# A change to a kernel

A Trainium2 kernel in raw Bass. Each change is traced through the code before it is run; then its result is given, and at the end why.

## The inputs

From the reference program:

~~~python
D_MODEL = 2048
BATCH = 1
SEQ = 256
DEPTH = 1
D_RNN = 2048
RNN_BLOCKS = 16
RNN_BLOCK_W = D_RNN // RNN_BLOCKS
CONV_W = 4
LRU_C = 8.0
HEAD_DIM = 128
HEADS_PER_GROUP = 8
DILATED_GROUPS = ((128, 1), (512, 4), (2048, 16))
N_GROUPS = len(DILATED_GROUPS)
N_ATTN_HEADS = N_GROUPS * HEADS_PER_GROUP
D_QKV = N_ATTN_HEADS * HEAD_DIM
D_ATTN_OUT = HEADS_PER_GROUP * HEAD_DIM
ATTN_BLOCK = 128
ROPE_THETA = 500000.0
ROT_DIM = HEAD_DIM // 4
NORM_EPS = 1e-6
SPLIT_SIZES = (D_RNN, D_RNN, D_QKV, D_QKV, D_QKV, D_ATTN_OUT, D_MODEL, D_MODEL)
D_IN_TOTAL = 2 * D_RNN + 3 * D_QKV + D_ATTN_OUT + 2 * D_MODEL
DEPTH_2 = 2
CHUNK = 64
Q_BLOCK = 128
EPS = 1e-6
N_BRANCH = 3
BRANCH_WIDTH = D_MODEL // 2
A_NOPE = 128
A_ROPE = 64
A_V = 128
A_HEADS = BRANCH_WIDTH // A_V
A_Q_RANK = D_MODEL // 4
A_KV_RANK = D_MODEL // 8
A_ROPE_THETA = 10000.0
B_DK = 64
B_DV = 128
B_HEADS = BRANCH_WIDTH // B_DV
B_ROT = B_DK // 4
B_ROPE_THETA = 500000.0
C_DH = 128
C_LEFT_CHUNKS = 8
def setup_inputs(seed=0):
    out = dict(first_inputs(seed))
    for name, value in second_inputs(seed + 1).items():
        if name != "x":
            out[name + "_2"] = value
    return out
def setup_inputs(seed=0):
    import zlib
    import numpy as np
    out = dict(_drawn_inputs(seed))
    spreads = {}
    factors = {'b_rg': 8.0,
     'b_ig': 8.0,
     'ln_post_g': 3.62,
     'g_pre_2': 6.128,
     'a_g_cq_2': 8.0,
     'a_g_ckv_2': 8.0,
     'a_g_q_2': 8.0,
     'a_g_k_2': 8.0,
     'b_g_q_2': 8.0,
     'b_g_k_2': 8.0,
     'b_lam_2': 3.01,
     'b_g_sub_2': 8.0,
     'c_g_q_2': 8.0,
     'c_g_k_2': 8.0,
     'c_rel_bias_2': 6.784}
    for name, (base, spread) in spreads.items():
        noise = np.random.default_rng([zlib.crc32(name.encode()), seed]).standard_normal(out[name].shape)
        drawn = base * np.exp(spread * noise) if base else spread * noise
        out[name] = jnp.asarray(drawn.astype(out[name].dtype))
    for name, factor in factors.items():
        out[name] = (out[name] * factor).astype(out[name].dtype)
    return out
~~~

## The kernel

This version passes the check below. Parts that the changes do not touch are left out, as marked.

~~~python
from contextlib import ExitStack
import numpy as np
import concourse.bass as bass
from concourse import mybir
F32 = mybir.dt.float32
F32R = mybir.dt.float32r
ALU = mybir.AluOpType
ACT = mybir.ActivationFunctionType
AX = mybir.AxisListType
P = 128
S = 256
D = 2048
NT = D // P
UC = 2048
CH = 256
NCH = D // CH
# ... lines 17 to 20 left out
RNN_X, RNN_G, QKV, D_QKV = 0, 2048, 4096, 3072
# ... lines 22 to 25 left out
A_CQ, A_CKV, A_KR, A_Z = 0, 512, 768, 832
# ... lines 27 to 32 left out
V_PRE, V_CW, V_CB, V_BR, V_BI, V_LAM, V_POST, N_V1 = 0, 16, 80, 96, 112, 128, 144, 160
W_PRE, W_CQ, W_CKV, W_AQN, W_AQR, W_AKN, W_AKR = 0, 16, 20, 22, 23, 24, 25
# ... lines 35 to 41 left out
        first, _, last = word[len(what):].partition("-")
# ... lines 43 to 71 left out
U_RX, U_RG, U_GR, U_YR, U_P1 = 0, 16, 32, 48, 64
C_RX, C_RG, C_GR, C_YR, C_P1 = 0, 8, 16, 24, 32
U_YA = U_P1 + PAIRS * units("1")
C_YA = C_P1 + PAIRS * CHUNKS["1"]
U_WO, C_WO = U_YA + 8, C_YA + 8
U_L, C_L = U_WO + 16, C_WO + 8
# ... lines 78 to 84 left out
        LU[_n], LC[_n] = LU_BR[_k] + 8, LC_BR[_k] + 8
LU_WO, LC_WO = LU_BR["C"] + 8, LC_BR["C"] + 8
LU_N, LC_N = LU_WO + 16, LC_WO + 8
# ... lines 88 to 94 stand in the diff
        self.eng, self.sem, self.base, self.n = eng, sem, 0, 0
    def done(self, ins):
        ins.then_inc(self.sem, 1)
        self.n += 1
        self.eng.wait_ge(self.sem, self.base + self.n)
# ... lines 100 to 107 left out
def build(nc, xT, w_in, w_gate, w_rnn, w_att, w_o, w_in2, w_uq, w_ukv, w_br, w_out2,
          vec1, vec2, blam, consts, tabs, bias_c, outT):
    ctx = ExitStack()
    with ctx:
        def sb(name, cols, dt=F32):
            return ctx.enter_context(nc.sbuf_tensor(name, [P, cols], dt))
        def sem(name):
            return ctx.enter_context(nc.semaphore(name))
        raw = sb("raw", 2 * UC)
# ... lines 117 to 125 left out
        v1 = sb("v1", N_V1)
# ... lines 127 to 131 left out
        hl4 = hl[:, :].rearrange("p (s h n) -> p s h n", s=2, h=2)
        h3 = hT[:, :].rearrange("p (t n) -> p t n", n=512)
        u3 = uT[:, :].rearrange("p (t n) -> p t n", n=512)
        x3 = xres[:, :].rearrange("p (t n) -> p t n", n=S)
        m3 = mix[:, :].rearrange("p (t n) -> p t n", n=S)
        g3 = gat[:, :].rearrange("p (t n) -> p t n", n=S)
# ... lines 138 to 140 left out
        quarters = [slice(4 * q, 4 * q + 4) for q in range(4)]
# ... lines 142 to 152 left out
        sq_sum, sq_new, scale = nt3[:, 0:2, :], nt3[:, 2:4, :], nt3[:, 8, :]
# ... lines 154 to 165 left out
        raw_landed = [[sem(f"raw_landed{j}{h}") for h in range(2)] for j in range(2)]
        x_landed = [sem(f"x_landed{q}") for q in range(4)]
        vec_landed, cst_landed, tab_landed, rw_landed, lam_landed, out_stored = (
            sem(n) for n in ("vec_landed", "cst_landed", "tab_landed", "rw_landed", "lam_landed", "out_stored"))
        hi_done, lo_done, half_done = sem("hi_done"), sem("lo_done"), sem("half_done")
        corr_copied, evac_done = sem("corr_copied"), sem("evac_done")
        bank_done, bank_copied, bank_stored = sem("bank_done"), sem("bank_copied"), sem("bank_stored")
# ... lines 173 to 180 stand in the diff
        sp_exp, sp_done, sp_y = sem("sp_exp"), sem("sp_done"), sem("sp_y")
        g_sig = sem("g_sig")
        z_sig, sq_hi, sq_ready, ones_ready, norm_done, r_ready, normed, rot_done, qk_ready = (
            sem(n) for n in ("z_sig", "sq_hi", "sq_ready", "ones_ready", "norm_done", "r_ready", "normed", "rot_done", "qk_ready"))
        scores_done, max_ready, exp_done, probs_ready, tr_done, pt_ready, pv_done = (
            sem(n) for n in ("scores_done", "max_ready", "exp_done", "probs_ready", "tr_done", "pt_ready",
                             "pv_done"))
        o_ready, o_hi, u_ready = sem("o_ready"), sem("o_hi"), sem("u_ready")
# ... lines 189 to 195 left out
        block = ctx.enter_context(nc.Block())
# ... lines 197 to 242 left out
        def _(sp):
            def load(u, j, src, n=UC, apart=None, halves=(0, 1)):
                k, half = src.shape[0] // (2 * P), src.shape[0] // 2
                for h in halves:
                    sp.wait_ge(lo_done, 2 * u + h + 1)
                    a = j % 2 * UC + h * (apart or n // 2)
                    sp.dma_start(raw[:, a:a + n // 2].rearrange("p (k n) -> p k n", k=k),
                                 src[half * h:half * h + half, :].rearrange("(k p) n -> p k n", p=P))\
                        .then_inc(raw_landed[j % 2][h], 16)
            def wide(u, j, w, col, k0=0):
                load(u, j, w[bass.ds(k0, 1024), bass.ds(col, CH)])
            def product(w, col, u0, first=0, end=NCH):
# ... lines 255 to 260 stand in the diff
                        wide(u0 + 2 * i + j, j, w, (2 * i + j) * CH)
            def rnn_weights(h):
                if h:
                    sp.wait_ge(rc_mm, 8)
                for j in range(2):
                    sp.dma_start(x3[:, 8 + 4 * j:12 + 4 * j, :].rearrange("p t n -> p (t n)"),
# ... lines 267 to 278 stand in the diff
            rnn_weights(1)
            product(w_in, RNN_G, U_RG, 6)
            product(w_in, G_RNN, U_GR)
            product(w_rnn, 0, U_YR)
            sp.dma_start(tab[:, :], tabs[0]).then_inc(tab_landed, 16)
# ... lines 284 to 296 left out
            def layer_vectors(l):
                sp.wait_ge(u_ready, 2 * (PAIRS + 12 * l))
                sp.dma_start(v2[:, :], vec2[l * P:l * P + P, :]).then_inc(vec_landed, 16)
                sp.dma_start(nt3[:, 9, :], blam[l * P:l * P + P, :]).then_inc(lam_landed, 16)
            layer_vectors(0)
            product(w_o, 0, U_WO)
            for l in range(2):
                ul = U_L + l * LU_N
                def wide2(u, j, col, k0):
                    load(u, j, w_in2[bass.ds(l * D + k0, 1024), bass.ds(col, CH)])
# ... lines 307 to 312 stand in the diff
                                .rearrange("p h (k n) -> p h k n", n=P)
                            for h in range(2):
                                sp.wait_ge(lo_done, 2 * (ul + 2 * c + j) + h + 1)
                                for e, landed in enumerate((raw_landed[j][h], kr_landed[j][h])):
# ... lines 317 to 368 left out
        def _(pe):
            def mm(out, lhsT, rhs, start, stop):
                return nc.tensor.matmul(out, lhsT, rhs, start=start, stop=stop, skip_group_check=True)
            def split_view(j, n):
                return [hl4[:, j % 2, h, :].rearrange("p (k n) -> p k n", n=n) if UC % n == 0 else
                        hl4[:, j % 2, h, 0:UC // n * n].rearrange("p (k n) -> p k n", n=n) for h in range(2)]
            def feature_major(b, subs, wh, wl, op, ks, start, stop, base):
                for n, k in enumerate(ks):
                    for s in range(subs):
                        mm(pg3[:, b + s, :], wh[:, k - base, s * P:s * P + P], op[:, k, :], start and n == 0, False)
                    for s in range(subs):
                        ins = mm(pg3[:, b + s, S:], wl[:, k - base, s * P:s * P + P], op[:, k, 0:S], False,
                                 stop and n == len(ks) - 1)
                return ins
            def token_major(b, hiw, both, op, ks, start, stop, base):
                for n, k in enumerate(ks):
                    for s in range(2):
                        mm(pg3[:, b + s, :], op[:, k, s * P:s * P + P], both[:, k - base], start and n == 0, False)
                    for s in range(2):
                        ins = mm(pg3[:, b + s, S:], op[:, k, S + s * P:S + s * P + P], hiw[:, k - base], False,
                                 stop and n == len(ks) - 1)
                return ins
            def apart_view(j, n):
# ... lines 392 to 398 stand in the diff
                wh, wl = split_view(j, CH)
                if form == "r":
                    wh, wl = (w.rearrange("p h (k n) -> p h k n", n=P) for w in apart_view(j, 512))
                for h in halves:
                    pe.wait_ge(lo_done, 2 * u + h + 5)
                    if first and h == 0 and c is not None:
# ... lines 405 to 416 stand in the diff
                            ins = feature_major(b, subs, wh[:, h], wl[:, h], op, ks, begin, end, base + 4 * h)
                        elif form == "t":
                            ins = token_major(b, wh, both_view(j, CH), op, ks, begin, end, base)
                        else:
                            ins = feature_major(b, subs, wh, wl, op, ks, begin, end, base)
                    ins.then_inc(half_done, 1)
            def product(u0, c0, op, ready, by_bank=False):
                chunks = NCH // 2 - by_bank
                with pe.Fori(0, chunks) as i:
                    for j in range(2):
                        for k in range(2):
                            unit(u0 + 4 * i + 2 * j + k, k, c0 + 2 * i + j, j, op, k == 0, k == 1,
                                 ready=(lambda ks: ready(ks[0] // 4)) if j == 0 else None)
                if by_bank:
                    for c in (NCH - 2, NCH - 1):
                        unit(u0 + 2 * c, 0, c0 + c, c, op, True, False)
                        if c < NCH - 1:
                            unit(u0 + 2 * c + 1, 1, c0 + c, c, op, False, True)
                    last_unit_by_bank(u0 + 2 * NCH - 1, op)
            def last_unit_by_bank(u, op):
                wh, wl = split_view(1, CH)
                pe.wait_ge(lo_done, 2 * u + 6)
                for s in range(2):
                    col = slice(s * P, s * P + P)
# ... lines 441 to 446 left out
            def h_split(n):
                return lambda q: pe.wait_ge(h_ready, 4 * n + q + 1)
            def half_product(u0, c0, count):
                with pe.Fori(0, NCH // 2) as i:
                    for j in range(2):
                        unit(u0 + 2 * i + j, j, c0 + 2 * i + j, j, u3, True, True, form="k",
                             ready=lambda ks: pe.wait_ge(u_ready, count - 7 + ks[-1]))
            def post_sum():
# ... lines 455 to 457 left out
                for t in range(2):
                    pe.wait_ge(n_last, t + 1)
                    ins = nc.tensor.matmul(pa3[:, 3, 0:S], ones, sq_new[:, t, :], start=False, stop=t == 1)
                ins.then_inc(n_mean, 1)
# ... lines 462 to 469 stand in the diff
                for k in range(4):
                    t = 4 * (q % 2) + k
                    if q:
                        pe.wait_ge(rc_sig, 4 * q + k - 3)
                    for j in range(2):
                        w = xres[:, (8 + 4 * j) * S:(12 + 4 * j) * S]
# ... lines 476 to 489 stand in the diff
                for _, q in rec_pe[c]:
                    recurrence_gates(q)
            product(U_YR, C_YR, u3, lambda q: pe.wait_ge(ru_ready, 1 + q))
# ... lines 493 to 577 left out
            def pair(kind, l, p, u, c, bank=0):
# ... lines 579 to 583 left out
                for what, j in EVENTS[kind]:
# ... lines 585 to 601 left out
                    elif what in "uh":
                        n, halves = (j, (0, 1)) if what == "u" else (j // 2, (j % 2,))
# ... lines 604 to 634 left out
                pair("1", 0, p, U_P1 + p * units("1"), C_P1 + p * CHUNKS["1"])
            half_product(U_YA, C_YA, 2 * PAIRS)
            product(U_WO, C_WO, h3, lambda q: pe.wait_ge(mix_ready, 1 + q), by_bank=True)
# ... lines 638 to 644 stand in the diff
                            nc.tensor.matmul(pa3[:, 0, 0:S], ones, m3[:, 6 + t, :], start=t == 0, stop=t == 3)
                        for t in range(2):
                            nc.tensor.matmul(pa3[:, 0, S:], ones, m3[:, 10 + t, :], start=t == 0, stop=t == 1,
                                             skip_group_check=True)
                        nc.tensor.matmul(pa3[:, 1, 0:S], blk, m3[:, 12, :], start=True, stop=True).then_inc(a_sum, 1)
                    for j in range(2):
# ... lines 651 to 661 stand in the diff
                for kind in "ABC":
                    turns = 2 if kind == "A" else 1
                    with pe.Fori(0, PAIRS // turns) as i:
# ... lines 665 to 668 left out
                product(ul + LU_WO, cl_ + LC_WO, h3, lambda q: pe.wait_ge(mix_ready, 4 * l + 5 + q),
                        by_bank=l == 1)
        @block.scalar
        def _(act):
            steps = Steps(act, act_steps)
            def hi(u0, j, halves=(0, 1), n=UC // 2):
                landed = 8 * u0 + 16 * (j // 2 + 1)
                for h in halves:
                    if not (isinstance(u0, int) and u0 + j < 2):
                        act.wait_ge(half_done, 2 * (u0 + j) + h - 3)
                    act.wait_ge(raw_landed[j % 2][h], landed)
# ... lines 680 to 687 stand in the diff
                    .then_inc(corr_copied, 1 + skipped)
            def copy_corr_by_bank(u_last, c, n):
                act.wait_ge(bank_done, n + 1)
                act.wait_ge(evac_done, c + 1)
                nc.scalar.activation(cr[:, 1, 0, :], pg3[:, 2, S:], ACT.Copy).then_inc(bank_copied, 1)
                act.wait_ge(half_done, 2 * u_last + 2)
                nc.scalar.activation(cr[:, 1, 1, :], pg3[:, 3, S:], ACT.Copy).then_inc(corr_copied, 1)
            def product(u0, c0, gates=None):
                with act.Fori(0, NCH // 2) as i:
                    if gates is not None:
                        gate_sigmoid(i, c0, gates)
                    for j in range(2):
                        hi(u0 + 4 * i, 2 * j + 2)
                        copy_corr(u0 + 4 * i + 2 * j + 1, c0 + 2 * i + j, j)
                        hi(u0 + 4 * i, 2 * j + 3)
# ... lines 703 to 721 left out
            def squares(out, q):
                nc.scalar.activation(out[:, quarters[q], :], x3[:, quarters[q], :], ACT.Square).then_inc(n_sq, 1)
            def norm_scale(n):
                act.wait_ge(n_mean, n + 1)
                rsqrt(scale, pa3[:, 3, 0:S], 1.0 / D, n_rs)
            def split_h(n, src, parts):
                for q in parts:
                    act.wait_ge(n_val, 4 * n + q + 1)
                    nc.scalar.activation(h3[:, quarters[q], 0:S], src[:, quarters[q], :], ACT.Copy).then_inc(n_hi, 1)
            def gained(out, x, gain, tiles):
                for t in tiles:
                    ins = nc.scalar.activation(out[:, t, 0:S], x[:, t, :], ACT.Identity, scale=gain[:, t:t + 1])
                return ins
# ... lines 735 to 740 left out
            def recurrence(step, q):
# ... lines 742 to 780 left out
                elif step == "gs":
                    act.wait_ge(evac_done, C_RG + 2 * q + 2 + 2)
                    act.wait_ge(rc_scan, q // 2 + 2)
                    nc.scalar.activation(rec_gate[q], g3[:, quarters[q], :], ACT.Sigmoid).then_inc(rc_gs, 1)
                elif step == "split":
                    act.wait_ge(rc_val, q + 1)
# ... lines 787 to 807 stand in the diff
            for c in range(2 * NCH):
                hi(U_RG + 2 * c, 2)
                copy_corr(U_RG + 2 * c + 1, C_RG + c, c)
                hi(U_RG + 2 * c, 3)
# ... lines 812 to 816 left out
            def exponentials(kind, e, hd):
                nmax, lsum, _ = head_stats(kind, e)
# ... lines 819 to 831 left out
            def pair(kind, l, p, u, c, bank=0):
                pi = pi_of(kind, l, p)
                ends = chunk_of_unit(kind)
                for what, j in ACT_EVENTS[kind]:
                    hd = 2 * pi + j
                    if kind == "A" and what in "uh":
                        n, halves = (j, (0, 1)) if what == "u" else (j // 2, (j % 2,))
# ... lines 839 to 847 left out
                    elif what in "uh":
                        n, halves = (j, (0, 1)) if what == "u" else (j // 2, (j % 2,))
# ... lines 850 to 894 left out
            for c in range(NCH):
                hi(U_WO + 2 * c, 2)
                if c < NCH - 1:
                    copy_corr(U_WO + 2 * c + 1, C_WO + c, c)
                    hi(U_WO + 2 * c, 3)
                    act.wait_ge(evac_done, C_WO + c + 3)
                    gained(m3, g3, post, tiles_of(c)).then_inc(y_scaled, 1)
            copy_corr_by_bank(U_WO + 2 * NCH - 1, C_WO + NCH - 1, 0)
            hi(U_L, 1, (0,))
# ... lines 904 to 931 stand in the diff
                        act.wait_ge(evac_done, cl_ + 4 + 2)
                        nc.scalar.activation(m3[:, 6:12, :], m3[:, 0:6, :], ACT.Square)
                        nc.scalar.activation(m3[:, 12, :], kr, ACT.Square).then_inc(a_sq, 1)
# ... lines 935 to 969 left out
        def _(dve):
            steps = Steps(dve, dve_steps)
            tt, stt = nc.vector.tensor_tensor, nc.vector.scalar_tensor_tensor
            def lo(u0, j, halves=(0, 1), n=UC // 2):
                for h in halves:
                    dve.wait_ge(hi_done, 2 * (u0 + j) + h + 1)
                    a = h * UC // 2
                    tt(hl4[:, j % 2, 1, a:a + n], raw[:, bass.ds(j % 2 * UC + a, n)],
                       hl4[:, j % 2, 0, a:a + n].bitcast(F32), ALU.subtract).then_inc(lo_done, 1)
# ... lines 979 to 990 left out
            def product(u0, c0, dest):
                with dve.Fori(0, NCH // 2) as i:
                    for j in range(2):
                        lo(u0 + 4 * i, 2 * j + 2)
                        store(c0 + 2 * i + j, j, dest[:, bass.ds(4 * i + 2 * j, 2), :])
                        lo(u0 + 4 * i, 2 * j + 3)
# ... lines 997 to 1015 left out
            def mixed_half_product(u0, c0, gates, splits):
                def mix_lo(i):
                    dve.wait_ge(mix_hi, splits + i + 1)
                    tiles = slice(4 * i, 4 * i + 4)
# ... lines 1020 to 1035 left out
            def gained_lo(gain, tiles, n):
                dve.wait_ge(hp_hi, n)
                for t in tiles:
                    ins = stt(u3[:, t, S:], x3[:, t, :], gain[:, t:t + 1], u3[:, t, 0:S].bitcast(F32),
                              ALU.mult, ALU.subtract)
                ins.then_inc(hp_ready, 1)
            def normed_tiles(out, gain, q):
                for t in range(4 * q, 4 * q + 4):
                    ins = stt(out[:, t, :], x3[:, t, :], gain[:, t:t + 1], scale, ALU.mult, ALU.mult)
                ins.then_inc(n_val, 1)
            def h_lo(h, src, q):
# ... lines 1047 to 1061 stand in the diff
            def over(table, n):
                return table.unsqueeze(1).broadcast_to([table.shape[0], n, S])
            def decay():
                la = v1[:, V_LAM:V_LAM + 16]
# ... lines 1066 to 1082 left out
            def convolution(q):
                _, _, xc, mq = rec(q)
# ... lines 1085 to 1093 left out
            def recurrence(step, q):
# ... lines 1095 to 1117 left out
                else:
                    dve.wait_ge(rc_hi, q + 1)
                    uq = u3[:, quarters[q], :]
                    tt(uq[:, :, S:], mq, uq[:, :, 0:S].bitcast(F32), ALU.subtract).then_inc(ru_ready, 1)
            nc.vector.memset(eps, EPS).then_inc(lo_done, 4)
            nc.vector.memset(lam2, 0.0).then_inc(evac_done, 2)
# ... lines 1124 to 1150 stand in the diff
            for c in range(2 * NCH):
                lo(U_RG + 2 * c, 2)
                if c in (NCH, NCH + 2):
# ... lines 1154 to 1177 left out
            def maxima(kind, e, hd):
# ... lines 1179 to 1186 left out
                nmax, _, _ = head_stats(kind, e)
# ... lines 1188 to 1318 left out
            pre = v2[:, W_PRE:W_PRE + NT]
# ... lines 1320 to 1328 left out
            last = C_WO + NCH - 1
            dve.wait_ge(n_sum, PRE_SUMS[0] + NCH)
            steps.done(join_bank(last, 0, g3[:, NT - 2, :], 0))
            tt(sq_new[:, 0, :], g3[:, NT - 2, :], g3[:, NT - 2, :], ALU.mult).then_inc(n_last, 1)
# ... lines 1333 to 1350 stand in the diff
                prod = nt3[:, 3, 0:128].rearrange("p (a n) -> p a n", a=2)
                steps.done(tt(prod, lv[:, :, 0, :], lv[:, :, 1, :], ALU.mult))
                nc.vector.tensor_reduce(lam2, prod, AX.X, ALU.add).then_inc(lam_prod, 1)
            def lambda_value(l):
                dve.wait_ge(lam_exp, l + 1)
                steps.done(tt(lam, lam2[:, 0:1], lam2[:, 1:2], ALU.subtract))
# ... lines 1357 to 1372 stand in the diff
                        scaled_store(cl_ + c, c, out, n)
                    else:
# ... lines 1375 to 1385 stand in the diff
                        lambda_value(l)
                    if c == 5:
# ... lines 1388 to 1408 left out
                for c in range(NCH):
                    last = c == NCH - 1
# ... lines 1411 to 1417 stand in the diff
                        tt(xt[:, 0, :], xt[:, 0, :], t[:, 0, :], ALU.add).then_inc(bank_stored, 1)
                        steps.done(join_bank(co + c, 1, t[:, 1, :]))
                        tt(xt[:, 1, :], xt[:, 1, :], t[:, 1, :], ALU.add).then_inc(evac_done, 1)
                        continue
                    steps.done(join(co + c, c, t))
# ... lines 1423 to 1429 stand in the diff
                    if not last:
                        lo(uo + 2 * c, 3)
# ... lines 1432 to 1437 stand in the diff
    q = np.arange(S)[:, None]
    k = np.arange(S)[None, :]
    out = np.zeros((3, P, N_TAB), np.float32)
# ... lines 1441 to 1463 left out
def kernel(**inputs):
# ... lines 1465 to 1467 left out
    def tiles(v):
# ... lines 1469 to 1473 left out
        tiles(a[n][0]) for n in ("conv_b", "b_rg", "b_ig", "lru_lambda", "ln_post_g")], axis=1)
# ... lines 1475 to 1511 left out
~~~

## The check

Each version is built for the chip and then run in the instruction-level simulator with its race detector on. The run must end, and the outputs must be finite and agree with the reference within bounds. A version can fail by a data race, a semaphore race, a deadlock, NaN or inf, wrong values, a read of memory that it has not written, or a refusal by the build. The simulator fills memory that was never written with NaN and refuses most reads of bytes that still belong to an earlier tile.

## Change 1, to the kernel above

~~~diff
--- before.py
+++ after.py
@@ -88,7 +88,12 @@
 PI = {"A": 0, "B": 1, "C": 2}
 RAW_CHUNKS, RAW_HEAD = 5, 6
 PRE_SUMS = [1, 2 + NCH, 4 + 2 * NCH]
-FIRST_TILES = [range(0, 2), range(2, 4), range(4, 8), range(8, 12), range(12, 16)]
+RX_TILES = [range(0, 2), range(2, 4), range(4, 8), range(8, 12), range(12, 16)]
+FIRST_TILES = [range(0, 1), range(1, 2)] + [range(t, t + 2) for t in range(2, 16, 2)]
+ON_POOL = [3, 4, 7, 8]
+PAIR_TILES = [range(t, t + 2) for t in range(0, 16, 2)]
+RAW_TILES = [RX_TILES, FIRST_TILES, PAIR_TILES]
+RAW_BASE = [0, len(RX_TILES), len(RX_TILES) + len(FIRST_TILES)]
 G_YR, G_YA, G_L, G_N = 0, NCH, 2 * NCH, 3 * NCH
 class Steps:
     def __init__(self, eng, sem):
@@ -173,8 +178,10 @@
         act_steps, dve_steps = sem("act_steps"), sem("dve_steps")
         n_sq, n_sum, n_mean, n_rs, n_val, n_hi, h_ready = (
             sem(n) for n in ("n_sq", "n_sum", "n_mean", "n_rs", "n_val", "n_hi", "h_ready"))
-        x_ready, n_last, y_scaled, hp_hi, hp_ready = (
-            sem(n) for n in ("x_ready", "n_last", "y_scaled", "hp_hi", "hp_ready"))
+        x_ready, x_pool, x_mult, n_last, y_scaled, hp_hi, hp_ready = (
+            sem(n) for n in ("x_ready", "x_pool", "x_mult", "n_last", "y_scaled", "hp_hi", "hp_ready"))
+        x_first, first_landed, first_hi, first_lo, n_part = (
+            sem(n) for n in ("x_first", "first_landed", "first_hi", "first_lo", "n_part"))
         rc_tap, rc_conv, rc_mm, rc_sig, rc_a2, rc_e, rc_root, rc_ix, rc_scan, rc_gs, rc_val, rc_hi, ru_ready = (
             sem(n) for n in ("rc_tap", "rc_conv", "rc_mm", "rc_sig", "rc_a2", "rc_e", "rc_root", "rc_ix", "rc_scan",
                              "rc_gs", "rc_val", "rc_hi", "ru_ready"))
@@ -255,6 +262,12 @@
                 with sp.Fori(first, end) as i:
                     for j in range(2):
                         wide(u0 + 2 * i + j, j, w, col + i * CH, 1024 * j)
+            def opening_half(u0, q, h, w, col, k0):
+                sp.wait_ge(lo_done, 2 * (u0 + q) + h + 1)
+                a = q % 2 * UC + h * UC // 2
+                sp.dma_start(raw[:, a:a + UC // 2].rearrange("p (k n) -> p k n", n=CH),
+                             w[k0 + 512 * q:k0 + 512 * q + 512, col + h * CH:col + h * CH + CH]
+                             .rearrange("(k p) n -> p k n", p=P)).then_inc(raw_landed[q % 2][h], 16)
             def half_product(w, u0):
                 with sp.Fori(0, NCH // 2) as i:
                     for j in range(2):
@@ -267,12 +280,18 @@
                                  w_gate[j, :, 1024 * h:1024 * h + 1024]).then_inc(rw_landed, 16)
             sp.dma_start(v1[:, :], vec1).then_inc(vec_landed, 16)
             x_in = xT.rearrange("(t p) n -> p t n", p=P)
-            for q in range(4):
-                j, h = q // 2, q % 2
+            for n in range(2):
+                sp.dma_start(x3[:, 2 * n:2 * n + 2, :], x_in[:, 2 * n:2 * n + 2, :]).then_inc((x_first, x_landed[0])[n], 16)
+                sp.dma_start(raw[:, 512 * n:512 * n + 512].rearrange("p (k n) -> p k n", k=2),
+                             w_in[S * n:S * n + S, RNN_X:RNN_X + CH].rearrange("(k p) n -> p k n", p=P))\
+                    .then_inc((first_landed, raw_landed[0][0])[n], 16)
+            opening_half(U_RX, 0, 1, w_in, RNN_X, 0)
+            for q in range(1, 4):
                 sp.dma_start(x3[:, quarters[q], :], x_in[:, quarters[q], :]).then_inc(x_landed[q], 16)
-                load(U_RX + j, j, w_in[1024 * j:1024 * j + 1024, RNN_X:RNN_X + CH], halves=(h,))
+                for h in range(2):
+                    opening_half(U_RX, q, h, w_in, RNN_X, 0)
             sp.dma_start(cst[:, :], consts).then_inc(cst_landed, 16)
-            product(w_in, RNN_X, U_RX, 1)
+            product(w_in, RNN_X, U_RX, 2)
             sp.wait_ge(h_ready, 4)
             rnn_weights(0)
             product(w_in, RNN_G, U_RG, 0, 6)
@@ -307,6 +326,10 @@
                 cols = [A_CQ, A_CQ + CH, A_CKV, A_KR] + [A_Z + CH * j for j in range(4)]
                 for c, col in enumerate(cols):
                     for j in range(2):
+                        if l == 0 and c < 2:
+                            for h in range(2):
+                                opening_half(ul, 2 * c + j, h, w_in2, A_CQ, 0)
+                            continue
                         if c == 3:
                             src = w_in2[bass.ds(l * D + 1024 * j, 1024), bass.ds(col, 64)]
                             dst = raw[:, j * UC:j * UC + UC].rearrange("p (h n) -> p h n", h=2)[:, :, 0:512]\
@@ -392,7 +415,26 @@
                 return [hl4[:, j % 2, h, :].rearrange("p (s n) -> p s n", s=2)[:, :, 0:n] for h in range(2)]
             def both_view(j, n):
                 return hl4[:, j % 2, :, :].rearrange("p h (k n) -> p k h n", n=n)
-            def unit(u, j, c, cj, op, first, last, form="f", subs=2, ready=None, halves=(0, 1), early=None):
+            def opening(u0, c0, tiles_ready, first_parts, weights_parts=None, summed=None):
+                for q in range(4):
+                    wh, wl = split_view(q % 2, CH)
+                    for h in range(2):
+                        if weights_parts is None or (q, h) != (0, 0):
+                            pe.wait_ge(lo_done, 2 * (u0 + q) + h + 5)
+                        if q == 0:
+                            pe.wait_ge(evac_done, c0 + h + 1)
+                        parts = [range(4 * q, 4 * q + 2), range(4 * q + 2, 4 * q + 4)] if q or h else first_parts
+                        for n, ks in enumerate(parts):
+                            if weights_parts is not None and (q, h) == (0, 0):
+                                pe.wait_ge(*weights_parts[n])
+                            if h == 0:
+                                tiles_ready(ks)
+                            ins = feature_major(2 * h, 2, wh, wl, u3, ks, q == 0 and n == 0, q == 3 and n == len(parts) - 1,
+                                                4 * q - 4 * h)
+                        ins.then_inc(half_done, 1)
+                        if summed is not None and (q, h) == (3, 0):
+                            summed()
+            def unit(u, j, c, cj, op, first, last, form="f", subs=2, ready=None, halves=(0, 1)):
                 base = 0 if first else 8
                 if form == "k":
                     base, first, last = 0, True, True
@@ -405,12 +447,8 @@
                         pe.wait_ge(evac_done, c + 1)
                     start, stop = first and h == 0, last and h == 1
                     parts = [range(base + 4 * h, base + 4 * h + 4)] if form != "k" or h == 0 else [(4, 5), (6, 7)]
-                    if early is not None and h == 0:
-                        parts = [(0, 1), (2, 3)]
                     for n, ks in enumerate(parts):
-                        if early is not None and h == 0 and n == 0:
-                            pe.wait_ge(hp_ready, early)
-                        elif ready is not None:
+                        if ready is not None:
                             ready(ks)
                         b, begin, end = 2 * (cj % 2), start and n == 0, stop and n == len(parts) - 1
                         if form == "r":
@@ -462,8 +500,8 @@
             def pre_sum(k):
                 pe.wait_ge(n_sum, PRE_SUMS[k])
                 nc.tensor.matmul(pa3[:, 3, 0:S], ones, sq_new[:, 0, :], start=True, stop=True).then_inc(n_mean, 1)
-            def raw_ready(first):
-                return lambda ks: pe.wait_ge(hp_ready, first[ks[0] // 4])
+            def raw_ready(n):
+                return lambda ks: pe.wait_ge(hp_ready, RAW_BASE[n] + 1 + [ks[-1] in t for t in RAW_TILES[n]].index(True))
             def recurrence_gates(q):
                 pe.wait_ge(rc_conv, q + 1)
                 pe.wait_ge(rw_landed, 32 * (q // 2 + 1))
@@ -476,14 +514,14 @@
                         ins = nc.tensor.matmul(pa3[:, k, j * S:j * S + S], w[:, t * P:t * P + P], x3[:, t, :],
                                                start=True, stop=True, skip_group_check=True)
                     ins.then_inc(rc_mm, 1)
-            for c in range(NCH):
+            def first_sum():
+                pe.wait_ge(cst_landed, 16)
+                pre_sum(0)
+            opening(U_RX, C_RX, raw_ready(0), RX_TILES[0:2], [(first_lo, 1), (lo_done, 2 * U_RX + 5)], first_sum)
+            for c in range(2, NCH):
                 for j in range(2):
                     unit(U_RX + 2 * c + j, j, C_RX + c, c, u3 if c < RAW_CHUNKS else h3, j == 0, j == 1,
-                         ready=raw_ready([1, 2, 3, 4]) if c == 0 else
-                         (lambda ks: h_split(0)(ks[0] // 4)) if c == RAW_CHUNKS else None)
-                    if (c, j) == (1, 0):
-                        pe.wait_ge(cst_landed, 16)
-                        pre_sum(0)
+                         ready=(lambda ks: h_split(0)(ks[0] // 4)) if c == RAW_CHUNKS else None)
             for c in range(2 * NCH):
                 for j in range(2):
                     unit(U_RG + 2 * c + j, j, C_RG + c, c, h3, j == 0, j == 1)
@@ -638,7 +676,9 @@
             post_sum()
             for l in range(2):
                 ul, cl_ = U_L + l * LU_N, C_L + l * LC_N
-                for c in range(8):
+                if l == 0:
+                    opening(ul, cl_, raw_ready(1), FIRST_TILES[0:3], None, lambda: pre_sum(1))
+                for c in range(2 - 2 * l, 8):
                     if c == 6:
                         pe.wait_ge(a_sq, l + 1)
                         for t in range(4):
@@ -651,11 +691,10 @@
                         for halves in ((0,), (1,)):
                             unit(ul + 2 * c + j, j, cl_ + c, c, u3 if c < RAW_HEAD else h3, j == 0, j == 1,
                                  "r" if c == 3 else "f", subs=1 if c == 3 else 2,
-                                 ready=raw_ready([[6, 7, 8, 9], [11, 13, 15, 17]][l]) if c == 0 else
-                                 (lambda ks: h_split(1 + l)(ks[0] // 4)) if c == RAW_HEAD else None, halves=halves,
-                                 early=5 if c == 0 and l == 0 and j == 0 else None)
-                            if (c, j, halves[0]) == ((1, 0, 1), (0, 1, 0))[l]:
-                                pre_sum(1 + l)
+                                 ready=raw_ready(2) if c == 0 else
+                                 (lambda ks: h_split(1 + l)(ks[0] // 4)) if c == RAW_HEAD else None, halves=halves)
+                            if (l, c, j, halves[0]) == (1, 0, 1, 0):
+                                pre_sum(2)
                 pe.wait_ge(a_val, l + 1)
                 pe.wait_ge(tab_landed, 16 * (1 + 6 * l + 1))
                 nc.tensor.matmul(pa3[:, 2, 0:S], tab[:, T_R:T_R + P], kr, start=True, stop=True).then_inc(a_rot, 1)
@@ -680,8 +719,8 @@
                     a = h * UC // 2
                     nc.scalar.activation(hl4[:, j % 2, 0, a:a + n], raw[:, bass.ds(j % 2 * UC + a, n)], ACT.Copy)\
                         .then_inc(hi_done, 1)
-            def copy_corr(u_last, c, cj, n=2, skipped=0):
-                act.wait_ge(half_done, 2 * u_last + 2)
+            def copy_corr(u_last, c, cj, n=2, skipped=0, halves=2):
+                act.wait_ge(half_done, 2 * u_last + halves)
                 act.wait_ge(evac_done, c + 1)
                 b = 2 * (cj % 2)
                 nc.scalar.activation(cr[:, cj % 2, 0:n, :], pg3[:, b:b + n, S:], ACT.Copy)\
@@ -787,21 +826,34 @@
                     nc.scalar.activation(u3[:, quarters[q], 0:S], mq, ACT.Copy).then_inc(rc_hi, 1)
             exp_table()
             act.wait_ge(vec_landed, 16)
-            for q in range(4):
-                act.wait_ge(x_landed[q], 16)
-                gained(u3, x3, v1[:, V_PRE:V_PRE + NT], range(4 * q, 4 * q + 4)).then_inc(hp_hi, 1)
-                hi(U_RX, q // 2, (q % 2,))
-            for c in range(NCH):
+            def opening_end(u0, c0, n):
+                hi(u0, 4, (0,))
+                copy_corr(u0 + 3, c0, 0, halves=1)
+                norm_scale(n)
+                hi(u0, 4, (1,))
+                copy_corr(u0 + 3, c0 + 1, 1)
+                hi(u0, 5)
+            for n, tiles in enumerate(RX_TILES):
+                act.wait_ge(x_landed[n - 1] if n else x_first, 16)
+                gained(u3, x3, v1[:, V_PRE:V_PRE + NT], tiles).then_inc(hp_hi, 1)
+                if n == 0:
+                    act.wait_ge(first_landed, 16)
+                    nc.scalar.activation(hl4[:, 0, 0, 0:512], raw[:, 0:512], ACT.Copy).then_inc(first_hi, 1)
+                elif n == 1:
+                    act.wait_ge(raw_landed[0][0], 16)
+                    nc.scalar.activation(hl4[:, 0, 0, 512:1024], raw[:, 512:1024], ACT.Copy).then_inc(hi_done, 1)
+                    hi(U_RX, 0, (1,))
+                else:
+                    hi(U_RX, n - 1)
+                if n:
+                    squares(g3, n - 1)
+            opening_end(U_RX, C_RX, 0)
+            for c in range(2, NCH):
                 hi(U_RX + 2 * c, 2)
-                if c == 0:
-                    for q in range(4):
-                        squares(g3, q)
-                if c == 1:
-                    norm_scale(0)
                 copy_corr(U_RX + 2 * c + 1, C_RX + c, c)
                 hi(U_RX + 2 * c, 3)
-                if c in (2, 3):
-                    split_h(0, g3, (2 * c - 4, 2 * c - 3))
+                if c in (2, 3, 4):
+                    split_h(0, g3, {2: (0,), 3: (1, 2), 4: (3,)}[c])
                 if c == 6:
                     act.wait_ge(sp_y, 1)
                     nc.scalar.activation(sp_t[2], sp_t[1], ACT.Exp, scale=-1.0).then_inc(sp_exp, 1)
@@ -904,28 +956,44 @@
             act.wait_ge(evac_done, C_WO + NCH + 2)
             gained(m3, g3, post, tiles_of(NCH - 1)).then_inc(y_scaled, 1)
             norm_scale(1)
-            hi(U_L, 1, (1,))
             act.wait_ge(vec_landed, 32)
             pre = v2[:, W_PRE:W_PRE + NT]
             for n, tiles in enumerate(FIRST_TILES):
-                act.wait_ge(x_ready, n + 1)
+                if n in ON_POOL:
+                    act.wait_ge(x_pool, ON_POOL.index(n) + 1)
+                else:
+                    act.wait_ge(x_ready, n + 1 - sum(k < n for k in ON_POOL))
                 gained(u3, x3, pre, tiles).then_inc(hp_hi, 1)
-                if n:
-                    squares(m3, n - 1)
+                if n == 3:
+                    hi(U_L, 1, (1,))
+                elif n == 4:
+                    hi(U_L, 2)
+                    squares(m3, 0)
+                elif n == 6:
+                    squares(m3, 1)
+                    hi(U_L, 3, (0,))
+            hi(U_L, 3, (1,))
+            squares(m3, 2)
+            squares(m3, 3)
             for l in range(2):
                 ul, cl_ = U_L + l * LU_N, C_L + l * LC_N
-                for c in range(8):
+                if l == 0:
+                    opening_end(ul, cl_, 2)
+                    split_h(1, g3, (0, 1))
+                for c in range(2 - 2 * l, 8):
                     for j in range(2):
                         if c == 2:
                             for h in range(2):
                                 act.wait_ge(kr_landed[j][h], 16 * l + 16)
                         hi(ul, 2 * c + j + 2, n=512 if c == 2 else UC // 2)
                         if j == 0:
-                            if c == 1 - l:
-                                norm_scale(2 + l)
+                            if c == 0:
+                                norm_scale(3)
                             copy_corr(ul + 2 * c + 1, cl_ + c, c, 1 if c == 3 else 2)
-                    if c in (1, 2):
-                        split_h(1 + l, g3, (2 * c - 2, 2 * c - 1))
+                    if l == 0 and c == 2:
+                        split_h(1, g3, (2, 3))
+                    if l == 1 and c in (1, 2):
+                        split_h(2, g3, (2 * c - 2, 2 * c - 1))
                     if c == 3:
                         act.wait_ge(lam_prod, l + 1)
                         nc.scalar.activation(lam2, lam2, ACT.Exp).then_inc(lam_exp, 1)
@@ -1047,15 +1115,19 @@
                 dve.wait_ge(n_hi, 4 * h + q + 1)
                 hq = h3[:, quarters[q], :]
                 tt(hq[:, :, S:], src[:, quarters[q], :], hq[:, :, 0:S].bitcast(F32), ALU.subtract).then_inc(h_ready, 1)
-            def sum_squares(k, sq, u):
-                for q in range(1, 4):
-                    dve.wait_ge(n_sq, 4 * k + q + 1)
-                    steps.done(tt(sq[:, quarters[0], :], sq[:, quarters[0], :], sq[:, quarters[q], :], ALU.add))
-                lo(u, 3, (0,))
+            def sum_quarter(k, sq, q, to=0):
+                dve.wait_ge(n_sq, 4 * k + q + 1)
+                steps.done(tt(sq[:, quarters[to], :], sq[:, quarters[to], :], sq[:, quarters[q], :], ALU.add))
+            def sum_rest(sq):
                 steps.done(tt(sq_new, sq[:, 0:2, :], sq[:, 2:4, :], ALU.add))
                 tt(sq_new[:, 0, :], sq_new[:, 0, :], sq_new[:, 1, :], ALU.add).then_inc(n_sum, 1)
-                lo(u, 3, (1,))
-                lo(u, 4)
+            def opening_end(u0, c0, n, out):
+                lo(u0, 4, (0,))
+                dve.wait_ge(n_rs, n)
+                scaled_store(c0, 0, out[:, 0:2, :])
+                lo(u0, 4, (1,))
+                scaled_store(c0 + 1, 1, out[:, 2:4, :])
+                lo(u0, 5)
             def scaled_store(c, cj, out, n=2):
                 steps.done(join(c, cj, out, n))
                 tt(out, out, over(scale, n), ALU.mult).then_inc(evac_done, 1)
@@ -1124,27 +1196,36 @@
             nc.vector.memset(lam, 0.0)
             dve.wait_ge(vec_landed, 16)
             pre1 = v1[:, V_PRE:V_PRE + NT]
-            for q in range(4):
-                gained_lo(pre1, range(4 * q, 4 * q + 4), q + 1)
-                lo(U_RX, q // 2, (q % 2,))
-            for c in range(NCH):
-                if c != 1:
-                    lo(U_RX + 2 * c, 2)
-                if c == 0:
-                    sum_squares(0, g3, U_RX)
-                    dve.wait_ge(n_rs, 1)
+            for n, tiles in enumerate(RX_TILES):
+                gained_lo(pre1, tiles, n + 1)
+                if n == 0:
+                    dve.wait_ge(first_hi, 1)
+                    tt(hl4[:, 0, 1, 0:512], raw[:, 0:512], hl4[:, 0, 0, 0:512].bitcast(F32), ALU.subtract).then_inc(first_lo, 1)
+                elif n == 1:
+                    dve.wait_ge(hi_done, 1)
+                    tt(hl4[:, 0, 1, 512:1024], raw[:, 512:1024], hl4[:, 0, 0, 512:1024].bitcast(F32), ALU.subtract)\
+                        .then_inc(lo_done, 1)
+                    lo(U_RX, 0, (1,))
+                else:
+                    lo(U_RX, n - 1)
+                    sum_quarter(0, g3, n - 1)
+            sum_rest(g3)
+            opening_end(U_RX, C_RX, 1, m3)
+            for q in range(2):
+                normed_tiles(g3, pre1, q)
+            for c in range(2, NCH):
+                lo(U_RX + 2 * c, 2)
                 out = m3[:, 2 * c:2 * c + 2, :]
                 if c < RAW_CHUNKS:
                     scaled_store(C_RX + c, c, out)
                 else:
                     store(C_RX + c, c, out)
-                if c:
-                    lo(U_RX + 2 * c, 3)
-                if c in (0, 1):
-                    for q in (2 * c, 2 * c + 1):
+                lo(U_RX + 2 * c, 3)
+                if c == 2:
+                    for q in range(2, 4):
                         normed_tiles(g3, pre1, q)
-                if c in (2, 3):
-                    for q in (2 * c - 4, 2 * c - 3):
+                if c in (2, 3, 4):
+                    for q in {2: (0,), 3: (1, 2), 4: (3,)}[c]:
                         h_lo(0, g3, q)
                 if c == 6:
                     decay()
@@ -1333,18 +1414,40 @@
             join_bank(last, 1, g3[:, NT - 1, :]).then_inc(evac_done, 1)
             dve.wait_ge(evac_done, last + 3)
             tt(sq_new[:, 1, :], g3[:, NT - 1, :], g3[:, NT - 1, :], ALU.mult).then_inc(n_last, 1)
-            lo(U_L, 1)
+            lo(U_L, 1, (0,))
             dve.wait_ge(n_rs, 2)
             dve.wait_ge(x_landed[0], 32)
             dve.wait_ge(vec_landed, 32)
             dve.wait_ge(y_scaled, NCH)
-            for n, tiles in enumerate(FIRST_TILES):
-                k = slice(tiles[0], tiles[-1] + 1)
-                steps.done(tt(m3[:, k, :], m3[:, k, :], over(scale, len(tiles)), ALU.mult))
+            def new_x(n):
+                k = slice(FIRST_TILES[n][0], FIRST_TILES[n][-1] + 1)
+                steps.done(tt(m3[:, k, :], m3[:, k, :], over(scale, k.stop - k.start), ALU.mult))
                 tt(x3[:, k, :], x3[:, k, :], m3[:, k, :], ALU.add).then_inc(x_ready, 1)
-                if n:
-                    gained_lo(pre, FIRST_TILES[n - 1], 4 + n)
-            gained_lo(pre, FIRST_TILES[-1], 4 + len(FIRST_TILES))
+            def first_lo_of(n):
+                gained_lo(pre, FIRST_TILES[n], RAW_BASE[1] + 1 + n)
+            new_x(0)
+            steps.done(tt(m3[:, 1:2, :], m3[:, 1:2, :], over(scale, 1), ALU.mult))
+            first_lo_of(0)
+            tt(x3[:, 1:2, :], x3[:, 1:2, :], m3[:, 1:2, :], ALU.add).then_inc(x_ready, 1)
+            new_x(2)
+            for n in (1, 2, 3):
+                first_lo_of(n)
+            lo(U_L, 1, (1,))
+            first_lo_of(4)
+            new_x(5)
+            new_x(6)
+            lo(U_L, 2, (0,))
+            first_lo_of(5)
+            first_lo_of(6)
+            lo(U_L, 2, (1,))
+            lo(U_L, 3, (0,))
+            first_lo_of(7)
+            first_lo_of(8)
+            lo(U_L, 3, (1,))
+            sum_quarter(1, m3, 3, 2)
+            dve.wait_ge(n_part, 1)
+            steps.done(tt(m3[:, quarters[0], :], m3[:, quarters[0], :], m3[:, quarters[2], :], ALU.add))
+            sum_rest(m3)
             def lambda_sums(l):
                 dve.wait_ge(lam_landed, 16 * (l + 1))
                 lv = nt3[:, 9, :].rearrange("p (a b n) -> p a b n", a=2, b=2)
@@ -1357,16 +1460,16 @@
                 steps.done(tt(lam, lam, v2[:, W_LI:W_LI + 1], ALU.add))
             for l in range(2):
                 ul, cl_ = U_L + l * LU_N, C_L + l * LC_N
-                for c in range(8):
+                if l == 0:
+                    opening_end(ul, cl_, 3, m3)
+                    for q in range(2):
+                        normed_tiles(g3, pre, q)
+                for c in range(2 - 2 * l, 8):
                     short = 512 if c == 2 else UC // 2
-                    if c != 1 or l == 1:
-                        lo(ul, 2 * c + 2, n=short)
+                    lo(ul, 2 * c + 2, n=short)
                     if c == 0:
-                        if l == 0:
-                            sum_squares(1, m3, ul)
-                        else:
-                            lo(ul, 3)
-                        dve.wait_ge(n_rs, 3 + l)
+                        lo(ul, 3)
+                        dve.wait_ge(n_rs, 4)
                     n = 1 if c == 3 else 2
                     out = m3[:, 2 * c:2 * c + 2, :] if c < 3 else kr.unsqueeze(1) if c == 3 else z3[:, 2 * c - 8:2 * c - 6, :]
                     if c < RAW_HEAD:
@@ -1375,11 +1478,11 @@
                         store(cl_ + c, c, out, n)
                     if c:
                         lo(ul, 2 * c + 3, n=short)
-                    if c in (0, 1):
-                        for q in (2 * c, 2 * c + 1):
+                    if l == 0 and c == 2 or l == 1 and c < 2:
+                        for q in (2, 3) if l == 0 else (2 * c, 2 * c + 1):
                             normed_tiles(g3, pre, q)
-                    if 1 <= c <= 4:
-                        h_lo(1 + l, g3, c - 1)
+                    if l == 0 and 2 <= c <= 5 or l == 1 and 1 <= c <= 4:
+                        h_lo(1 + l, g3, c - 2 + l)
                     if c == 2:
                         lambda_sums(l)
                     elif c == 4:
@@ -1411,7 +1514,7 @@
                     if l == 0 or not last:
                         lo(uo + 2 * c, 2)
                     if l == 0 and c:
-                        gained_lo(pre, range(2 * c - 2, 2 * c), 9 + c)
+                        gained_lo(pre, PAIR_TILES[c - 1], RAW_BASE[2] + c)
                     t, xt = cr[:, c % 2, :, :], x3[:, 2 * c:2 * c + 2, :]
                     if l == 1 and last:
                         steps.done(join_bank(co + c, 0, t[:, 0, :], 1))
@@ -1423,7 +1526,7 @@
                     tt(xt, xt, t, ALU.add).then_inc(evac_done, 1)
                     if l == 0 and last:
                         lo(uo + 2 * c, 3)
-                        gained_lo(pre, range(2 * c, 2 * c + 2), 10 + c)
+                        gained_lo(pre, PAIR_TILES[c], RAW_BASE[2] + 1 + c)
                     if l == 0:
                         steps.done(chunk_squares(co + c, xt))
                         add_squares(PRE_SUMS[1] + 1 + c)
@@ -1432,6 +1535,19 @@
                 if l == 0:
                     dve.wait_ge(n_sum, PRE_SUMS[2] - 1)
                     tt(sq_new[:, 0, :], sq_sum[:, 0, :], sq_sum[:, 1, :], ALU.add).then_inc(n_sum, 1)
+        @block.gpsimd
+        def _(pool):
+            tt = nc.gpsimd.tensor_tensor
+            pool.wait_ge(n_rs, 2)
+            pool.wait_ge(x_landed[0], 32)
+            pool.wait_ge(y_scaled, NCH)
+            for n, g in enumerate(ON_POOL):
+                k = slice(FIRST_TILES[g][0], FIRST_TILES[g][-1] + 1)
+                tt(m3[:, k, :], m3[:, k, :], scale.unsqueeze(1).broadcast_to([P, 2, S]), ALU.mult).then_inc(x_mult, 1)
+                pool.wait_ge(x_mult, n + 1)
+                tt(x3[:, k, :], x3[:, k, :], m3[:, k, :], ALU.add).then_inc(x_pool, 1)
+            pool.wait_ge(n_sq, 6)
+            tt(m3[:, quarters[0], :], m3[:, quarters[0], :], m3[:, quarters[1], :], ALU.add).then_inc(n_part, 1)
 ACT_PAIR_STEPS = {"A": 2, "B": 4, "C": 2}
 def tables():
     pos = np.arange(S, dtype=np.float32)
~~~

### Trace

1. Diff, in order.
- Constants: RX_TILES (5 groups), FIRST_TILES (now 9), ON_POOL, PAIR_TILES (8), RAW_BASE = [0, 5, 14].
- New semaphores: x_pool, x_mult, x_first, first_landed, first_hi, first_lo, n_part.
- SP: `opening_half` loads 512 rows by 256 columns into one half of a `raw` slot. It is used for the first four units and for layer 0's first four; `product(..., 2)` follows.
- PE: `opening` does chunks 0 and 1 together in banks 0-3. `early` is gone, `raw_ready` is indexed, and the pre_sum places move.
- ACT: `opening_end`, `halves` in copy_corr, and new orders of hi, squares and split_h.
- DVE: sum_squares is split into sum_quarter and sum_rest; new orders of lo, new_x and first_lo_of.
- Pool: a new block on m3, x3 and `scale`.

2. Weight layout. Is the k index right? `opening_half` puts tiles 4q..4q+3 of chunk h at q%2*2048 + h*1024. PE uses base 4q-4h, so k-base = 4h..4h+3. For q=3, h=1: base 8, k 12..15 gives 4..7, columns 1024-2047 of slot 1. Correct.

3. PSUM. Chunk h uses banks 2h and 2h+1. `start` holds only at q=0, n=0, and inside feature_major only for its first k, so each bank is cleared once over its full 512 columns. Interleaving is harmless, because the Trainium skill's PSUM page makes the clear per bank and quadrant. `stop` comes at q=3, last part. The evac_done waits c0+1 and c0+2 cover the previous users of the two bank pairs.

4. Early copying. `copy_corr(u0 + 3, c0, 0, halves=1)` waits half_done 2(u0+3)+1, the increment of (q=3, h=0). Chunk c0 is then complete in banks 0-1 while PE goes on in 2-3. No bank is shared. Chunk c0+1 waits the full 2(u0+3)+2.

5. First unit, split loads. raw[0:512] signals first_landed, ACT signals first_hi and DVE first_lo; raw[512:1024] follows through raw_landed[0][0]=16, hi_done=1 and lo_done=5 (the memset gives 4). PE waits first_lo 1 for k 0,1 and lo_done 5 for k 2,3. Half 1 waits lo_done 6. SP's unit 2, half 0 waits lo_done 5, posted after both DVE reads on a FIFO engine. x tiles 0,1 use x_first and 2,3 use x_landed[0]; `squares(g3, 0)` comes at n=1, after both. Closed.

6. Counts of landed loads. Unit 2 needs raw_landed[0][h] ≥ 32: q=0 gave 16 and q=2 gives 16. Unit 4 needs 48, from `product(..., 2)`. x_landed[0] gets 16 at first, so the later wait for 32 keeps its meaning.

7. Could the first opening deadlock? ACT at n=3 does hi of unit 2, needing half_done 1 and 2 from q=0; at n=4 hi of unit 3 needs 3 and 4 from q=1, whose tiles need hp_ready 3. DVE posts that at n=2. PE's `first_sum` after (3,0) needs n_sum 1. DVE's sum_quarter(3) needs n_sq 4, posted after hi of unit 3, which depends only on q=1. cst_landed is issued after opening_half q=3, whose wait is lo_done 8, unit 1. No cycle.

8. h3 of the first norm. n_val 1,2 come after DVE's opening_end, 3,4 at c=2. ACT splits quarter 0 at c=2, 1 and 2 at c=3, 3 at c=4; h_lo follows the same order. PE needs h3 at c=5. rnn_weights(0) overwrites x3 tiles 8-15 after h_ready 4, later than every normed_tiles read.

9. hp counts. RX gives 5; first_lo_of(n) waits hp_hi 6+n, and its calls run 0..8 in order. raw_ready(1) for tiles 8,9 asks 5+1+5=11, group 5. Layer 1: tiles 0-3 ask 14+1+1=16, the second pair; DVE waits 14+c for pair c-1. The final wait is 22 = 14+8.

10. x_ready: DVE posts for groups 0,1,2,5,6, five in all. ACT asks 1,2,3, then 6-2=4 and 7-2=5. x_pool asks 1..4 for groups 3,4,7,8, and Pool posts four.

11. Pool operands. It waits n_rs 2 (`scale`), x_landed[0] 32 (x3) and y_scaled 8 (m3), as DVE does. All are SBUF fp32. The GPSIMD page warns that consecutive Pool instructions are not a barrier; here x_mult is awaited between multiply and add. Its tiles 4-7 and 12-15 are disjoint from DVE's 0-3 and 8-11.

12. Does ACT's squares overwrite m3 too soon? squares(m3,0) comes at n=4, after x_ready 3; squares(m3,1) at n=6, after x_pool 2; 2 and 3 after all nine groups. The x_pool increment sits on the add that reads m3. Pool's last add waits n_sq 6 (4 old + 2), so quarters 0 and 1 are written. DVE adds quarter 3 to 2 after n_sq 8, then waits n_part before touching quarter 0. Closed.

13. norm_scale(2) rewrites `scale`: ACT has waited x_ready 5 and x_pool 4, past all multiplies. pre_sum(1) rewrites the pa3 bank after n_sum 10 (1+8+1), which DVE posts after n_rs 2, past ACT's earlier read. sq_new is rewritten after post_sum by the same chain.

14. Layer 0 deadlock test. ACT hi of unit 2 at n=4 needs half_done 2U_L+1 and +2: PE q=0 needs hp_ready 8 (groups 0-2), which DVE gives without unit 2. hi of unit 3, half 0 at n=6 needs q=1, h=0: hp_ready 9,10 and lo of unit 1, half 0. DVE has posted both before new_x(5). q=1, h=1 needs lo of unit 1, half 1, after ACT's n=3. DVE's lo of unit 2, half 0 follows new_x(6), matching ACT's needs at n=5,6. first_lo_of(7,8) needs x_pool 3,4, free of DVE. Then n_sq 8, n_part, n_sum 10, n_mean 3, n_rs 3 follow without a cycle.

15. Layer 0 tail. ACT loop c=2 handles units 6,7 (short), after opening_end did 4,5; DVE does likewise. split_h 2,3 at c=2 waits n_val 7,8, posted at DVE's c=2; h_lo runs c=2..5, before PE's c=6. Layer 1: DVE does unit 3 at c=0 and waits n_rs 4; ACT's norm_scale(3) and PE's pre_sum(2) stand at c=0 as before. Pool's m3 reads precede the later m3[6:12] squares through n_part and evac_done.

16. The bodies of join, rsqrt and the x3 reload are left out; nothing printed contradicts them. The riskiest new access is the three-engine sharing of m3 around the squares, closed by x_pool, n_sq 6 and n_part. No fault was found, so the forecast is that the version passes.

Verdict before the run: it passes the check (chance of passing: 85 in 100).

### Result

The version passed the check. It also gave the right result on a Trainium2 chip.

## Why change 1 passed

A near version failed with a semaphore race:

~~~text
SemaphoreRace: Activation (I-11788) waits for semaphore $104 x_landed0 >= 16, which can be met by SP (I-53) (incremented it to 16) and also by SP (I-55) (incremented it to 32): on hardware the wait may pass after either.
~~~

From that version to this one:

~~~diff
--- before.py
+++ after.py
@@ -181,5 +181,6 @@
         x_ready, x_pool, x_mult, n_last, y_scaled, hp_hi, hp_ready = (
             sem(n) for n in ("x_ready", "x_pool", "x_mult", "n_last", "y_scaled", "hp_hi", "hp_ready"))
-        first_landed, first_hi, first_lo, n_part = sem("first_landed"), sem("first_hi"), sem("first_lo"), sem("n_part")
+        x_first, first_landed, first_hi, first_lo, n_part = (
+            sem(n) for n in ("x_first", "first_landed", "first_hi", "first_lo", "n_part"))
         rc_tap, rc_conv, rc_mm, rc_sig, rc_a2, rc_e, rc_root, rc_ix, rc_scan, rc_gs, rc_val, rc_hi, ru_ready = (
             sem(n) for n in ("rc_tap", "rc_conv", "rc_mm", "rc_sig", "rc_a2", "rc_e", "rc_root", "rc_ix", "rc_scan",
@@ -281,5 +282,5 @@
             x_in = xT.rearrange("(t p) n -> p t n", p=P)
             for n in range(2):
-                sp.dma_start(x3[:, 2 * n:2 * n + 2, :], x_in[:, 2 * n:2 * n + 2, :]).then_inc(x_landed[0], 16)
+                sp.dma_start(x3[:, 2 * n:2 * n + 2, :], x_in[:, 2 * n:2 * n + 2, :]).then_inc((x_first, x_landed[0])[n], 16)
                 sp.dma_start(raw[:, 512 * n:512 * n + 512].rearrange("p (k n) -> p k n", k=2),
                              w_in[S * n:S * n + S, RNN_X:RNN_X + CH].rearrange("(k p) n -> p k n", p=P))\
@@ -834,5 +835,5 @@
                 hi(u0, 5)
             for n, tiles in enumerate(RX_TILES):
-                act.wait_ge(x_landed[max(n - 1, 0)], 32 if n == 1 else 16)
+                act.wait_ge(x_landed[n - 1] if n else x_first, 16)
                 gained(u3, x3, v1[:, V_PRE:V_PRE + NT], tiles).then_inc(hp_hi, 1)
                 if n == 0:
@@ -1416,5 +1417,5 @@
             lo(U_L, 1, (0,))
             dve.wait_ge(n_rs, 2)
-            dve.wait_ge(x_landed[0], 48)
+            dve.wait_ge(x_landed[0], 32)
             dve.wait_ge(vec_landed, 32)
             dve.wait_ge(y_scaled, NCH)
@@ -1539,5 +1540,5 @@
             tt = nc.gpsimd.tensor_tensor
             pool.wait_ge(n_rs, 2)
-            pool.wait_ge(x_landed[0], 48)
+            pool.wait_ge(x_landed[0], 32)
             pool.wait_ge(y_scaled, NCH)
             for n, g in enumerate(ON_POOL):
~~~

The first `x3` load is now two DMAs, tiles 0-1 and tiles 2-3, and ACT starts on the first pair alone. The easiest place to break is the semaphore of that early start. Here the first DMA signals `x_first` and the second `x_landed[0]`, by `.then_inc((x_first, x_landed[0])[n], 16)`, and ACT waits `x_landed[n - 1] if n else x_first` for 16. Each wait of 16 can be met by one DMA only.

In the near version both DMAs incremented `x_landed[0]`, and ACT waited for 16 at n=0 and 32 at n=1. The message says the wait `x_landed0 >= 16` can be met by either of two SP instructions. These are the two opening `x3` loads: the near version gives both to that semaphore, 16 each, and its waits for the later load ask 48. The rule comes from the message. The Trainium skill's page on DMA bandwidth and descriptors supports it: a DMA's engines finish independently, so with two DMAs in flight on one semaphore, 16 can be reached before the first has fully landed. `gained` could then have read tiles 0-1 too early; no chip run of the near version is shown.

With the first load moved away, the later DVE and Pool waits fall from 48 to 32. The passing version also ran correctly on the chip.

The trace in hindsight. Step 5 decided it: "x tiles 0,1 use x_first and 2,3 use x_landed[0]" names the separation, though not the race that a shared semaphore brings here. Step 6 recounts rightly: `x_landed[0]` gets 16 from the opening load, so 32 still means the later load.

Step 15 says "ACT loop c=2 handles units 6,7 (short), after opening_end did 4,5", and this is true. `opening_end` calls `hi(u0, 4, ...)` and `hi(u0, 5)`, and c=2 calls `2 * c + j + 2`, so 6 and 7 are right.

Steps 13 and 16 rest on left-out lines, among them `rsqrt`, `join` and the x3 reload. The pass settles those doubts for this kernel's inputs.

To carry over. When one DMA load is split so that a consumer can start on the first part, check that the wait for that part is on a semaphore the second DMA does not increment while both may be in flight, and recount later waits on the old semaphore.
